# A change to a kernel

A Trainium2 kernel in raw Bass. Each change is traced through the code before it is run; then its result is given, and at the end why.

## The inputs

From the reference program:

~~~python
D_MODEL = 1024
BATCH = 1
SEQ = 512
DEPTH = 2
GRID_W = 64
CTX_LEN = 256
EPS = 1e-6
ADA_SCALE = 0.5
HEAD_DIM = 128
BLOCK = 128
A_Q_HEADS = 8
A_KV_HEADS = 2
A_REP = A_Q_HEADS // A_KV_HEADS
WINDOW = 128
B_Q_HEADS = 8
B_KV_HEADS = 2
B_REP = B_Q_HEADS // B_KV_HEADS
ROPE_THETA = 10000.0
A_Q = A_Q_HEADS * HEAD_DIM
A_KV = A_KV_HEADS * HEAD_DIM
B_Q = B_Q_HEADS * HEAD_DIM
B_KV = B_KV_HEADS * HEAD_DIM
ATTN_SPLITS = [A_Q, A_KV, A_KV, A_Q, B_Q, B_KV, B_KV, B_Q]
ATTN_IN = sum(ATTN_SPLITS)
ATTN_WIDTH = A_Q + B_Q
D_INNER = 2 * D_MODEL
SSM_HEAD_DIM = 64
SSM_HEADS = D_INNER // SSM_HEAD_DIM
SSM_GROUPS = 8
D_STATE = 128
D_CONV = 3
SSM_CHUNK = 128
CONV_DIM = D_INNER + 2 * SSM_GROUPS * D_STATE
SSM_SPLITS = [D_INNER, CONV_DIM, 2 * SSM_HEADS]
SSM_IN = sum(SSM_SPLITS)
kernel_name = "hybrid_ctx_prefix_attn_ssd_backbone"
_drawn_inputs = setup_inputs
def setup_inputs(seed: int = 0) -> dict:
    key = jax.random.key(seed)
    ks = jax.random.split(key, 24)
    na = (DEPTH + 1) // 2
    ns = DEPTH // 2
    nrm = lambda k, shape, scale: jax.random.normal(k, shape, jnp.float32) * scale
    dt0 = jnp.exp(jax.random.uniform(ks[16], (ns, 2, SSM_HEADS), jnp.float32, math.log(1e-3), math.log(1e-1)))
    return {
        "x": nrm(ks[0], (BATCH, SEQ, D_MODEL), 1.0),
        "c": nrm(ks[1], (BATCH, D_MODEL), 1.0),
        "ctx": nrm(ks[2], (BATCH, CTX_LEN, D_MODEL), 1.0),
        "c_ctx": nrm(ks[3], (D_MODEL,), 1.0),
        "w_ada": nrm(ks[4], (DEPTH, D_MODEL, 3 * D_MODEL), ADA_SCALE * D_MODEL ** -0.5),
        "b_ada": nrm(ks[5], (DEPTH, 3 * D_MODEL), 0.01),
        "norm_pre": 1.0 + nrm(ks[6], (DEPTH, D_MODEL), 0.05),
        "norm_post": 1.0 + nrm(ks[7], (DEPTH, D_MODEL), 0.05),
        "attn_w_in": nrm(ks[8], (na, D_MODEL, ATTN_IN), D_MODEL ** -0.5),
        "attn_w_out": nrm(ks[9], (na, ATTN_WIDTH, D_MODEL), ATTN_WIDTH ** -0.5),
        "attn_sink": nrm(ks[10], (na, A_Q_HEADS), 0.5),
        "attn_q_norm": 1.0 + nrm(ks[11], (na, HEAD_DIM), 0.05),
        "attn_k_norm": 1.0 + nrm(ks[12], (na, HEAD_DIM), 0.05),
        "ssm_w_in": nrm(ks[13], (ns, D_MODEL, SSM_IN), D_MODEL ** -0.5),
        "ssm_conv_w": nrm(ks[14], (ns, D_CONV, CONV_DIM), D_CONV ** -0.5),
        "ssm_conv_b": nrm(ks[15], (ns, CONV_DIM), 0.01),
        "ssm_dt_bias": dt0 + jnp.log(-jnp.expm1(-dt0)),
        "ssm_a_log": jnp.log(jax.random.uniform(ks[17], (ns, 2, SSM_HEADS), jnp.float32, 1.0, 16.0)),
        "ssm_d": 1.0 + nrm(ks[18], (ns, SSM_HEADS), 0.1),
        "ssm_norm": 1.0 + nrm(ks[19], (ns, D_INNER), 0.05),
        "ssm_w_out": nrm(ks[20], (ns, D_INNER, D_MODEL), D_INNER ** -0.5),
    }
def setup_inputs(seed=0):
    import zlib
    import numpy as np
    out = dict(_drawn_inputs(seed))
    spreads = {}
    factors = {'b_ada': 2.812,
     'norm_post': 2.793,
     'attn_sink': 8.0,
     'attn_q_norm': 8.0,
     'attn_k_norm': 8.0,
     'ssm_conv_b': 8.0,
     'ssm_d': 4.044,
     'ssm_norm': 4.054}
    for name, (base, spread) in spreads.items():
        noise = np.random.default_rng([zlib.crc32(name.encode()), seed]).standard_normal(out[name].shape)
        drawn = base * np.exp(spread * noise) if base else spread * noise
        out[name] = __import__('jax').numpy.asarray(drawn.astype(out[name].dtype))
    for name, factor in factors.items():
        out[name] = (out[name] * factor).astype(out[name].dtype)
    return out
~~~

## The kernel

This version passes the check below. Parts that the changes do not touch are left out, as marked.

~~~python
import concourse.bass as bass
from concourse import mybir
from contextlib import ExitStack
P = 128
D_MODEL, SEQ, CTX = 1024, 512, 256
TOK = CTX + SEQ
TT = TOK // P
CT = CTX // P
KT = D_MODEL // P
EPS = 1e-6
HEADS = 16
GROUPS = 4
SCALE = P ** -0.5
NR = 4
ADA = 3 * KT
ADA_EARLY = 2 * KT
MASKED = -float(2 ** 100)
SSM_GROUPS = 8
# ... lines 19 to 25 left out
    at, where = 0, {}
# ... lines 27 to 31 left out
COLS, NCOLS = column_places()
# ... lines 33 to 38 left out
def build(nc, io):
    f32, f32r = mybir.dt.float32, mybir.dt.float32r
    ALU, ACT, AX = mybir.AluOpType, mybir.ActivationFunctionType, mybir.AxisListType
    PE_, V_, A_, G_ = nc.tensor, nc.vector, nc.scalar, nc.gpsimd
    ds = bass.ds
    keep = ExitStack()
    def sbuf(stack, name, shape, dt=f32):
        return stack.enter_context(nc.sbuf_tensor(name, shape, dt))
    def psum(name, shape):
        return keep.enter_context(nc.psum_tensor(name, shape, f32))
    def sem(name):
        return keep.enter_context(nc.semaphore(name))
    def f(ap):
        return ap.bitcast(f32)
    wraw = sbuf(keep, "wraw", [P, NR, KT, P])
    whi = sbuf(keep, "whi", [P, 2, KT, P], f32r)
    wlo = sbuf(keep, "wlo", [P, 2, KT, P], f32r)
    cols = sbuf(keep, "cols", [P, NCOLS])
    ident = sbuf(keep, "ident", [P, P])
    identr = sbuf(keep, "identr", [P, P], f32r)
    ones = sbuf(keep, "ones", [P, P])
# ... lines 60 to 65 stand in the diff
    rstd = sbuf(keep, "rstd", [P, 4, 8])
    half = sbuf(keep, "half", [P, 8])
    nothing = sbuf(keep, "nothing", [P, 1])
    gcolx = sbuf(keep, "gcolx", [P, 2, KT, 2])
    psL = [psum("psL0", [P, 512]), psum("psL1", [P, 512])]
    psC = psum("psC", [P, 512])
    psS = psum("psS", [P, 1024])
    psT = psum("psT", [P, 1024])
# ... lines 74 to 86 stand in the diff
        costab = sbuf(s, "costab", [P, SEQ])
        sintab = sbuf(s, "sintab", [P, SEQ])
# ... lines 89 to 95 left out
        QR = sbuf(s, "QR", [P, TOK])
# ... lines 97 to 99 left out
        Qhi = sbuf(s, "Qhi", [P, 2, TOK], f32r)
        Qlo = sbuf(s, "Qlo", [P, 2, TOK], f32r)
# ... lines 102 to 109 left out
        eall = sbuf(s, "eall", [P, 2])
        rinv = sbuf(s, "rinv", [P, 2])
# ... lines 112 to 117 stand in the diff
    with ExitStack() as s:
        Yparts = sbuf(s, "Yparts", [P, HEADS, 2, TOK], f32r)
        Yhi, Ylo = Yparts[:, :, 0, :], Yparts[:, :, 1, :]
        Yraw = X1[:, :, :].rearrange("p t d -> p (t d)")[:, 2 * D_MODEL:2 * D_MODEL + 2 * TOK].rearrange(
# ... lines 122 to 134 left out
    at = 0
# ... lines 136 to 184 left out
    ph = ExitStack()
    X2 = sbuf(ph, "X2", [P, TT, D_MODEL])
    with ExitStack() as s:
        Y1raw = sbuf(s, "Y1raw", [P, 2, SEQ])
# ... lines 189 to 191 left out
        grow1 = sbuf(s, "grow1", [P, D_MODEL])
        junk3 = sbuf(s, "junk3", [P, 512])
        dg1 = sbuf(s, "dg1", [P, KT, P])
    s_small_loaded = sem("small_loaded")
    s_x_loaded = [sem(f"x_loaded{t}") for t in range(TT // 2)]
# ... lines 197 to 206 stand in the diff
    s_x_transposed, s_h_scaled, s_h_hi, s_h_lo = sem("x_transposed"), sem("h_scaled"), sem("h_hi"), sem("h_lo")
    s_q_ctx_proj, s_q_lat_proj, s_g_ctx_proj, s_g_lat_proj = sem("q_ctx_proj"), sem("q_lat_proj"), sem("g_ctx_proj"), sem("g_lat_proj")
    s_rope_step = sem("rope_step")
    s_q_hi, s_q_lo = sem("q_hi"), sem("q_lo")
    s_qk_square_sums, s_qk_variance, s_qk_rstd = sem("qk_square_sums"), sem("qk_variance"), sem("qk_rstd")
# ... lines 212 to 217 left out
    s_late_modulation_columns = sem("late_modulation_columns")
    s_y_loaded = [sem(f"y_loaded{i}") for i in range(2)]
    s_y_hi, s_y_lo = sem("y_hi"), sem("y_lo")
    s_out_half, s_out_evacuated, s_out_squares = sem("out_half"), sem("out_evacuated"), sem("out_squares")
    s_gate_columns, s_gate_diag, s_gate_rows_out = sem("gate_columns"), sem("gate_diag"), sem("gate_rows_out")
# ... lines 223 to 228 left out
    s_tanh_ctx, s_tanh_lat, s_gate_ctx, s_gate_lat = sem("tanh_ctx"), sem("tanh_lat"), sem("gate_ctx"), sem("gate_lat")
# ... lines 230 to 239 stand in the diff
    W_OUT1 = W_SSM + 6 * SSM_GROUPS
    USES_SSM = [n + 2 * KT // NR for n in USES_OUT0]
    TRI_STEPS = 11
    Q_OUT1 = W_OUT1 - W_SSM
    USES_OUT1 = [n + Q_OUT1 // 3 for n in USES_SSM[:3]] + [USES_SSM[3] + 1]
# ... lines 245 to 253 stand in the diff
        return psC[:, kind * CTX:(kind + 1) * CTX]
    def col(name, i=0, n=1):
        a = COLS[name][0] + i
        return cols[:, a:a + n]
# ... lines 258 to 273 left out
    s_y_chunk, s_y_off_scaled, s_y_diag_d, s_y_off_sum, s_y_sum = sem("y_chunk"), sem("y_off_scaled"), sem("y_diag_d"), sem("y_off_sum"), sem("y_sum")
# ... lines 275 to 281 stand in the diff
    s_cb_done, s_y_off_done = sem("cb_done"), sem("y_off_done")
# ... lines 283 to 289 left out
    def bcast2(ap, n):
        return ap.unsqueeze(2).broadcast_to([P, n, 2])
    block = keep.enter_context(nc.Block())
    @block.sync
# ... lines 294 to 299 stand in the diff
            sp.dma_start(wraw[:, u % 2], io["w_in"][u]).then_inc(s_raw_weights_loaded[u % 2], 16)
        for k in range(KT):
            for n in (2 * k, 2 * k + 1):
                sp.dma_start(ada[:, n], io["w_ada"][n]).then_inc(s_ada_pair_loaded[k], 16)
# ... lines 304 to 306 left out
        sp.wait_ge(s_h_lo, KT)
# ... lines 308 to 322 stand in the diff
                sp.dma_start(wraw[:, c], io["w_in"][NW_KV + 2 * j + c]).then_inc(s_raw_weights_loaded[c], 16)
        def y_store(j, par):
            sp.wait_ge(s_y_gated, 3 * j + 3)
# ... lines 326 to 342 stand in the diff
        sp.wait_ge(s_pv_done, 3 * HEADS)
        sp.wait_ge(s_y_gated, 3 * HEADS)
        for c in range(NR, 2 * KT):
            if c == KT + NR:
                sp.wait_ge(s_y_lo, HEADS)
                for t in range(TT):
                    sp.dma_start(X1[:, t, :], io["xc"][t]).then_inc(s_x_reloaded, 16)
            sp.wait_ge(s_weight_lo, W_OUT0 + c - NR + 1)
            sp.dma_start(wraw[:, c % NR], io["w_out0"][c]).then_inc(s_raw_weights_loaded[c % NR], 16)
        sp.wait_ge(s_weight_lo, W_OUT0 + 2 * KT)
# ... lines 353 to 406 left out
    def due(s, light, heavy):
        for hs in range(GROUPS):
            if s == hs * BLOCKS + (heavy if hs == GROUPS - 1 else light):
                return hs
        return None
# ... lines 412 to 422 left out
    def free_hi_lo(eng, w, par, tile):
# ... lines 424 to 427 left out
        else:
            eng.wait_ge((s_q_lat_proj, s_g_lat_proj)[par], tile)
    @block.scalar
    def _(act):
        def weight_hi(tile, par, slot, use):
            w = 2 * tile + par
            act.wait_ge(s_raw_weights_loaded[slot], 16 * use)
            free_hi_lo(act, w, par, tile)
# ... lines 436 to 453 stand in the diff
            A_.activation(HS0[:, k % 2, 0:CTX], ps[:, 0:CTX], ACT.Identity, bias=mod[:, k, 1:2],
# ... lines 455 to 460 stand in the diff
                act.wait_ge(s_q_lo, e)
            if norm:
                A_.activation(SQ[:, 0:CTX], ctx_bank(e, 0), ACT.Square)
            A_.activation(QR[:, 0:CTX], ctx_bank(e, 0), ACT.Identity, scale=scale).then_inc(s_q_ctx_evacuated, 1)
        def q_lat(e, norm, scale):
            act.wait_ge(s_q_lat_proj, e + 1)
            if norm:
                A_.activation(SQ[:, CTX:TOK], psL[0][:, :], ACT.Square)
            A_.activation(QR[:, CTX:TOK], psL[0][:, :], ACT.Identity, scale=scale).then_inc(s_q_lat_evacuated, 1)
# ... lines 470 to 478 left out
        for g in range(GROUPS):
            norm = g >= 2
            scale = col("k_norm") if norm else 1.0
# ... lines 482 to 658 left out
        def conv_tanh(g, i, first=False):
# ... lines 660 to 782 left out
        def y1_load(k):
# ... lines 784 to 790 stand in the diff
            A_.activation(whi[:, (W_OUT1 + i) % 2], wraw[:, i % NR], ACT.Copy).then_inc(s_weight_hi, 1)
# ... lines 792 to 794 left out
        for nh in range(2):
            for c in range(KT):
# ... lines 797 to 799 left out
                if nh == 0:
# ... lines 801 to 807 stand in the diff
                if nh == 0 and c == 5:
                    act.wait_ge(s_gate1_rows, KT)
                    A_.activation(grow1[:], psT[:, :], ACT.Copy).then_inc(s_gate1_rows_out, 1)
# ... lines 811 to 815 left out
    @block.vector
# ... lines 817 to 848 stand in the diff
            x = QR[:, CTX:TOK]
# ... lines 850 to 854 left out
            V_.tensor_tensor(x, T1[:], T2[:], ALU.add).then_inc(s_rope_step, 1)
        def variance(u, factor=1.0):
            dve.wait_ge(s_qk_square_sums, u + 1)
            V_.tensor_scalar(vq[:], psV[:, 0:TT], factor / P, factor * EPS, ALU.mult,
                             ALU.add).then_inc(s_qk_variance, 1)
        def gate(e, par, part):
# ... lines 861 to 864 left out
            else:
                dve.wait_ge(s_tanh_lat, e + 1)
                V_.scalar_tensor_tensor(SG[:, par, CTX:TOK], TH[:, CTX:TOK], 1.0, psL[1][:, :], ALU.add,
                                        ALU.mult).then_inc(s_gate_lat, 1)
# ... lines 869 to 883 stand in the diff
            if g >= 2:
                dve.wait_ge(s_k_rstd_rows, g - 1)
                dve.wait_ge(s_rope_step, g + 1)
# ... lines 887 to 895 stand in the diff
                skip = lambda hs: hs is None or (last and hs == GROUPS - 1)
                tile = lambda hs: GROUPS + GROUPS * r + hs + 1
                if not skip(hs := due(s, 5, 6)):
                    gate(tile(hs), (hs + 1) % 2, 0)
                if not skip(hs := due(s, 6, 8)):
                    gate(tile(hs), (hs + 1) % 2, 1)
                if s < SLOTS:
# ... lines 903 to 906 left out
                    V_.reduce_max(smax[:, p], psS[:, a:TOK], AX.X).then_inc(s_score_max, 1)
                    dve.wait_ge(s_score_max, n + 1)
                    if banded:
                        V_.tensor_scalar(nmax[:, p], smax[:, p], -SCALE, nsink[:, ds(2 * r + hs, 1)], ALU.mult,
                                         ALU.min).then_inc(s_neg_max, 1)
                    else:
                        if b == 0:
# ... lines 914 to 919 stand in the diff
                        dve.wait_ge(s_sink_exp, 2 * BLOCKS * r + s + 1)
                        dve.wait_ge(s_probs, n + 1)
                        V_.tensor_tensor(eall[:, p], esum[:, p], esink[:, p], ALU.add).then_inc(s_denominator, 1)
# ... lines 923 to 932 left out
                if 1 <= s <= SLOTS:
# ... lines 934 to 937 left out
                    V_.tensor_tensor(PTlo[:, a // P:TT, q], psT[:, a:TOK].rearrange("p (t q) -> p t q", q=P),
                                     f(PThi[:, a // P:TT, q]), ALU.subtract).then_inc(s_probs_t_lo, 1)
                if s >= 3 and s % 2:
                    pair = (s - 3) // 2
                    hs, q = pair // PAIRS, pair % PAIRS
                    dve.wait_ge(s_pv_done, PAIRS * GROUPS * r + pair + 1)
                    if q == 0:
                        dve.wait_ge(s_y_stored, 16 * (GROUPS * r + hs + 1))
                    V_.tensor_tensor(Yst[:, hs % 2, q * 2 * P:(q + 1) * 2 * P], psV[:, 0:2 * P],
# ... lines 947 to 964 stand in the diff
                if u >= KT:
# ... lines 966 to 972 stand in the diff
            dve.wait_ge(s_y_hi, k + 1)
            V_.tensor_tensor(Ylo[:, k, :], Yraw[:, k % 2, :], f(Yhi[:, k, :]), ALU.subtract).then_inc(s_y_lo, 1)
            if k in (7, 11):
                gate_diag(0, (k - 7) // 4, 0)
        def out_first_half(layer, yo):
            n = OUT_TILES[layer]
            for t in range(n):
                dve.wait_ge(s_out_half, OUT_HALF[layer] + t + 1)
# ... lines 981 to 1012 left out
        V_.scalar_tensor_tensor(gain[:, 1], mod[:, ADA + KT:ADA + 2 * KT, :], 1.0, bcast2(col("pre", KT, KT), KT),
                                ALU.add, ALU.mult).then_inc(s_gain_columns, 1)
# ... lines 1015 to 1212 left out
    def _(pool):
# ... lines 1214 to 1218 left out
        G_.affine_select(out=ident[:], in_=ident[:], compare_op=ALU.not_equal, fill=1.0, base=0,
                         pattern=[[-1, P]], channel_multiplier=1).then_inc(s_constants_made, 1)
        pool.wait_ge(s_constants_made, 3)
        G_.tensor_copy(identr[:], ident[:]).then_inc(s_constants_made, 1)
        def inv_sqrt(dst, src, n, done):
            G_.tensor_tensor(dst, src, half[:, 0:n], ALU.pow).then_inc(done, 1)
        def weight_lo(w, par, slot):
            pool.wait_ge(s_weight_hi, w + 1)
            G_.tensor_tensor(wlo[:, par], wraw[:, slot], f(whi[:, par]), ALU.subtract).then_inc(s_weight_lo, 1)
# ... lines 1228 to 1235 stand in the diff
            G_.memset(T2[:, m * P:(m + 1) * P], 0.0).then_inc(s_band_masks, 1)
            pool.wait_ge(s_band_masks, 3 * m + 1)
            G_.affine_select(out=T2[:, m * P:(m + 1) * P], in_=T2[:, m * P:(m + 1) * P], compare_op=ALU.is_ge,
                             fill=MASKED, base=0, pattern=[[sign, P]], channel_multiplier=-sign).then_inc(s_band_masks, 1)
            pool.wait_ge(s_band_masks, 3 * m + 2)
            G_.tensor_copy(maskr[:, m, :], T2[:, m * P:(m + 1) * P]).then_inc(s_band_masks, 1)
# ... lines 1242 to 1270 stand in the diff
        for w in range(W_OUT0 + 2, W_OUT0 + 2 * KT):
            weight_lo(w, w % 2, (w - W_OUT0) % NR)
        def out_rstd(layer):
            for t in range(OUT_TILES[layer]):
                pool.wait_ge(s_variance, OUT_VAR[layer] + t + 2)
                inv_sqrt(rstd[:, 1 + 2 * layer, t:t + 1], vvar[:, 1 + 2 * layer, t:t + 1], 1, s_rstd)
        out_rstd(0)
        for b, (t0, t1) in enumerate(NORM_BATCHES):
            pool.wait_ge(s_variance, TT + 3 + b)
# ... lines 1280 to 1349 left out
        def weighted(g, i):
            if i >= 2:
                pool.wait_ge(s_x_weighted_lo, STEPS * g + i - 1)
            for d, u in ((0, FWD[i]), (1, BWD[i])):
                done = G_.tensor_tensor(by_head(xw[:, i % 2, d * GW:(d + 1) * GW], HD), by_head(xt[:, u, :], HD),
# ... lines 1355 to 1368 left out
    def _(pe):
# ... lines 1370 to 1374 left out
        def project(e, kind, part, k0, k1, w, done):
            par = kind
            toks = slice(0, CTX) if part == 0 else slice(CTX, TOK)
            out = ctx_bank(e, kind) if part == 0 else psL[kind][:, :]
            shared = isinstance(e, int) and e == 0 and part == 0 and kind == 1
            for i in range(k0, k1):
                k, m = divmod(i, 3)
                a = (whi, whi, wlo)[m][:, par, k, :]
                b = (hhi, hlo, hhi)[m][:, k, toks]
                last = PE_.matmul(out, a, b, start=i == 0 and not shared, stop=i == 3 * KT - 1, skip_group_check=True)
                if i == 3 * KT - 1:
                    last.then_inc(done, 1)
# ... lines 1387 to 1406 left out
        def tile_ready(w):
            pe.wait_ge(s_weight_hi, w + 1)
            pe.wait_ge(s_weight_lo, w + 1)
# ... lines 1410 to 1425 left out
        def finish_kv(g):
# ... lines 1427 to 1436 left out
            if g >= 2:
                pe.wait_ge(s_k_rstd_diag, g - 1)
                pe.wait_ge(s_v_lo, g + 1)
                for t in range(TT):
# ... lines 1441 to 1476 stand in the diff
            project_tile(e, 1, 2 * e + 1)
        def scores(r, s):
# ... lines 1479 to 1481 left out
            if b == 0:
                pe.wait_ge(s_q_lo, GROUPS + GROUPS * r + hs + 1)
# ... lines 1484 to 1487 left out
            if hi > lo:
# ... lines 1489 to 1491 left out
                if banded and i >= 1:
                    PE_.matmul(psS[:, a:a + P], identr[:], maskr[:, 0, :], start=False, stop=i == LT - 1,
                               skip_group_check=True)
                if banded and i < LT - 1:
                    PE_.matmul(psS[:, SEQ - P:SEQ], identr[:], maskr[:, 1, :], start=False, stop=True,
                               skip_group_check=True)
# ... lines 1498 to 1507 left out
        def values(r, pair):
            hs, q = pair // PAIRS, pair % PAIRS
            p = PAIRS * GROUPS * r + pair
            pe.wait_ge(s_probs_t_lo, 2 * p + 2)
            if pair:
# ... lines 1513 to 1523 stand in the diff
                (lo0, hi0, a0), (lo1, hi1, a1) = window(b, hs < 2), window(b + 1, hs < 2)
                slot = lambda kt, lo, a: a // P + kt - lo
                for kt in range(min(lo0, lo1), max(hi0, hi1)):
                    in0, in1 = lo0 <= kt < hi0, lo1 <= kt < hi1
                    if in0 and in1 and slot(kt, lo0, a0) == slot(kt, lo1, a1):
# ... lines 1529 to 1818 left out
def kernel(**inputs):
# ... lines 1820 to 1824 left out
    def tiles(w, columns):
        w = w[:, columns].reshape(KT, P, -1, P)
        return np.ascontiguousarray(w.transpose(2, 1, 0, 3))
# ... lines 1828 to 1857 left out
    for g in range(SSM_GROUPS):
        x = [tiles(wi, 2048 + 256 * g + np.arange(256)), tiles(wi, 4096 + P * g + np.arange(P)),
             tiles(wi, 5120 + P * g + np.arange(P))]
# ... lines 1861 to 1875 stand in the diff
        "w_dt": wi[:, 6144:6208].reshape(KT, P, 64).transpose(1, 0, 2),
        "w_out1": out_chunks(a["ssm_w_out"][0]),
        "cos": np.concatenate([cos, cos]), "sin": np.concatenate([sin, -sin]),
# ... lines 1879 to 1881 left out
    io = {k[3:]: nc.dram_tensor(k, v.shape, f32, kind="ExternalInput").ap() for k, v in arrays.items()}
    io["out"] = nc.dram_tensor("out", (LT, P, D_MODEL), f32, kind="ExternalOutput").ap()
    io["y_spill"] = nc.dram_tensor("y_spill", (HEADS, P, TOK), f32, kind="Internal").ap()
    io["x1_spill"] = nc.dram_tensor("x1_spill", (LT, P, D_MODEL), f32, kind="Internal").ap()
    io["y1_spill"] = nc.dram_tensor("y1_spill", (SSM_GROUPS, P, 2, SEQ), f32, kind="Internal").ap()
# ... lines 1887 to 1889 left out
~~~

## The check

Each version is built for the chip and then run in the instruction-level simulator with its race detector on. The run must end, and the outputs must be finite and agree with the reference within bounds. A version can fail by a data race, a semaphore race, a deadlock, NaN or inf, wrong values, a read of memory that it has not written, or a refusal by the build. The simulator fills memory that was never written with NaN and refuses most reads of bytes that still belong to an earlier tile.

## Change 1, to the kernel above

~~~diff
--- before.py
+++ after.py
@@ -60,6 +60,8 @@
     mod = sbuf(keep, "mod", [P, 2 * ADA, 2])
     csilu = sbuf(keep, "csilu", [P, KT, 2])
     cth = sbuf(keep, "cth", [P, KT, 2])
+    modp = sbuf(keep, "modp", [P, GROUPS, 2])
+    scale1 = sbuf(keep, "scale1", [P, KT])
     gain = sbuf(keep, "gain", [P, 2, KT, 2])
     ssq = sbuf(keep, "ssq", [P, 4, 8])
     vvar = sbuf(keep, "vvar", [P, 4, 8])
@@ -74,13 +76,14 @@
     psV = psum("psV", [P, 512])
     tok_bank = [psL[0][:, :], psL[1][:, :], psC[:, :], psS[:, 0:512], psS[:, 512:1024], psV[:, :]]
     ph = ExitStack()
+    crow = sbuf(ph, "crow", [P, 2, D_MODEL])
     hhi = sbuf(ph, "hhi", [P, KT, TOK], f32r)
     hlo = sbuf(ph, "hlo", [P, KT, TOK], f32r)
     with ExitStack() as s:
         X0 = sbuf(s, "X0", [P, TT, D_MODEL])
         HS0 = sbuf(s, "HS0", [P, 2, TOK])
         ada = sbuf(s, "ada", [P, ADA_EARLY, KT, P])
-        junk0 = sbuf(s, "junk0", [P, 3, D_MODEL])
+        junk0 = sbuf(s, "junk0", [P, 2, D_MODEL])
     with ExitStack() as s:
         rowt = sbuf(s, "rowt", [P, 8])
         nsink = sbuf(s, "nsink", [P, 8])
@@ -112,6 +115,7 @@
         vq = sbuf(s, "vq", [P, TT])
         rq = sbuf(s, "rq", [P, 2, TT])
         dgk = sbuf(s, "dgk", [P, TT, P])
+        junkm = sbuf(s, "junkm", [P, 1, D_MODEL])
     ph.close()
     ph = ExitStack()
     X1 = sbuf(ph, "X1", [P, TT, D_MODEL])
@@ -197,10 +201,10 @@
     s_raw_weights_loaded = [sem(f"raw_weights_loaded{i}") for i in range(NR)]
     s_constants_made = sem("constants_made")
     s_weight_hi, s_weight_lo, s_weight_used = sem("weight_hi"), sem("weight_lo"), sem("weight_used")
-    s_modulation_tile_done = sem("modulation_tile_done")
+    s_shift_tile_done, s_shift_columns = sem("shift_tile_done"), sem("shift_columns")
+    s_modulation_sum, s_silu_rows = sem("modulation_sum"), sem("silu_rows")
     s_ada_pair_loaded = [sem(f"ada_pair_loaded{k}") for k in range(KT)]
     s_silu_c_step = sem("silu_c_step")
-    s_modulation_columns = sem("modulation_columns")
     s_gain_columns = sem("gain_columns")
     s_sum_of_squares, s_variance, s_rstd = sem("sum_of_squares"), sem("variance"), sem("rstd")
     s_x_normed = sem("x_normed")
@@ -230,10 +234,15 @@
     NW_KV = 2 * GROUPS
     W_HEAD0 = NW_KV
     W_OUT0 = NW_KV + 2 * HEADS
-    LATE = 2 * ADA - ADA_EARLY
-    assert LATE == 2 * HEADS
+    PE_SHIFTS = KT - 2
+    EARLY_SUMS = 2 * (ADA_EARLY - PE_SHIFTS)
+    LATE_GATES = 2 * KT
+    GATE_SUMS = 3 * KT
+    def gate_sums(n):
+        return EARLY_SUMS + (2 * n if n <= KT else KT + n)
+    HEAD_SUMS = gate_sums(LATE_GATES)
     USES_HEAD0 = NW_KV // 2
-    USES_OUT0 = [USES_HEAD0 + HEADS] * 2 + [HEADS] * 2
+    USES_OUT0 = [USES_HEAD0 + HEADS] * 2 + [(LATE_GATES + HEADS) // 2] * 2
     STORED = 32
     W_DT = W_OUT0 + 2 * KT
     W_SSM = W_DT + 1
@@ -245,9 +254,8 @@
     BLOCKS = TT
     PAIRS = TT // 2
     SLOTS = GROUPS * BLOCKS
-    MODS = 2 * P
-    def mod_bank(first, n):
-        return psV[:, MODS + 2 * first:MODS + 2 * (first + n)].rearrange("p (a v) -> p a v", v=2)
+    def shift_bank(k):
+        return (psV[:, :], psL[0][:, :], psL[1][:, :])[k // 2][:, 2 * (k % 2):2 * (k % 2) + 2]
     def ctx_bank(e, kind):
         if kind and isinstance(e, int) and 0 < e < GROUPS:
             return psS[:, 0:CTX]
@@ -275,7 +283,6 @@
     s_x_d, s_y_gated1, s_y_squares, s_y_variance, s_y_rstd, s_y_normed = (sem("x_d"), sem("y_gated1"), sem("y_squares"), sem("y_variance"),
                                           sem("y_rstd"), sem("y_normed"))
     s_y_transposed, s_y_out, s_y1_stored = sem("y_transposed"), sem("y_out"), sem("y1_stored")
-    s_y1_loaded = [sem(f"y1_loaded{i}") for i in range(2)]
     s_gate1_diag, s_gate1_rows, s_gate1_rows_out, s_x1_reloaded = sem("gate1_diag"), sem("gate1_rows"), sem("gate1_rows_out"), sem("x1_reloaded")
     s_z_weight_used, s_conv_ctx_step, s_conv_lat_step, s_b_tokens_lo, s_halved_columns = (sem("z_weight_used"), sem("conv_ctx_step"), sem("conv_lat_step"),
                                        sem("b_tokens_lo"), sem("halved_columns"))
@@ -294,6 +301,8 @@
     def _(sp):
         sp.dma_start(csilu[:], io["cvec"]).then_inc(s_small_loaded, 16)
         sp.dma_start(cols[:], io["cols"]).then_inc(s_small_loaded, 16)
+        for v in range(2):
+            sp.dma_start(crow[:, v], io["crow"][v].partition_broadcast(P)).then_inc(s_small_loaded, 16)
         for t in range(TT):
             sp.dma_start(X0[:, t, :], io["xc"][t]).then_inc(s_x_loaded[t // 2], 16)
         def w_in_load(u):
@@ -308,15 +317,26 @@
         sp.dma_start(costab[:], io["cos"]).then_inc(s_tables_loaded, 16)
         sp.dma_start(sintab[:], io["sin"]).then_inc(s_tables_loaded, 16)
         sp.dma_start(rowt[:], io["rows"][ROWS["sink"][0]:ROWS["sink"][1]].partition_broadcast(P)).then_inc(s_tables_loaded, 16)
-        def late_loads(j):
-            for v in range(2):
-                if not (isinstance(j, int) and j == 0):
-                    sp.wait_ge(s_modulation_tile_done, ADA_EARLY + 2 * j + v - 1)
-                sp.dma_start(wraw[:, 2 + v], io["w_ada_late"][2 * j + v]).then_inc(s_raw_weights_loaded[2 + v], 16)
-        late_loads(0)
+        def gate_load(n):
+            if n >= 2:
+                sp.wait_ge(s_modulation_sum, gate_sums(n - 1))
+            sp.dma_start(wraw[:, 2 + n % 2], io["w_ada_late"][n]).then_inc(s_raw_weights_loaded[2 + n % 2], 16)
+        gate_load(0)
+        gate_load(1)
         for u in range(2, 2 * GROUPS + 2):
             sp.wait_ge(s_weight_lo, u - 1)
             w_in_load(u)
+            if u < 2 * GROUPS:
+                gate_load(2 * u - 2)
+                gate_load(2 * u - 1)
+        for n in range(4 * GROUPS - 2, LATE_GATES):
+            gate_load(n)
+        def head_tile_load(j, par):
+            if isinstance(j, int) and j < 2:
+                sp.wait_ge(s_modulation_sum, gate_sums(LATE_GATES - 1 + j))
+            else:
+                sp.wait_ge(s_modulation_sum, HEAD_SUMS + 2 * (j - 1))
+            sp.dma_start(wraw[:, 2 + par], io["w_ada_late"][LATE_GATES + j]).then_inc(s_raw_weights_loaded[2 + par], 16)
         def head_loads(j):
             for c in range(2):
                 sp.wait_ge(s_weight_lo, W_HEAD0 + 2 * (j - 1) + c + 1)
@@ -326,17 +346,18 @@
             sp.wait_ge(s_y_stored, 16 * j + STORED)
             sp.dma_start(io["y_spill"][j], Yst[:, par, :]).then_inc(s_y_stored, 16)
         head_loads(1)
+        head_tile_load(0, 0)
+        head_tile_load(1, 1)
         with sp.Fori(0, (HEADS - 2) // 2) as i:
             for e in range(2):
                 head_loads(2 * i + 2 + e)
-                late_loads(2 * i + 1 + e)
+                head_tile_load(2 * i + 2 + e, e)
                 y_store(2 * i + e, e)
-        late_loads(HEADS - 1)
         for c in range(2):
             sp.wait_ge(s_weight_lo, W_OUT0 - 2 + c + 1)
             sp.dma_start(wraw[:, c], io["w_out0"][c]).then_inc(s_raw_weights_loaded[c], 16)
         for c in range(2, NR):
-            sp.wait_ge(s_modulation_tile_done, ADA_EARLY + LATE - NR + c + 1)
+            sp.wait_ge(s_modulation_sum, HEAD_SUMS + 2 * (HEADS - NR + c + 1))
             sp.dma_start(wraw[:, c], io["w_out0"][c]).then_inc(s_raw_weights_loaded[c], 16)
         y_store(HEADS - 2, 0)
         y_store(HEADS - 1, 1)
@@ -436,18 +457,23 @@
             A_.activation(whi[:, par], wraw[:, slot], ACT.Copy).then_inc(s_weight_hi, 1)
         act.wait_ge(s_small_loaded, 32)
         A_.activation(cth[:], csilu[:], ACT.Tanh, scale=0.5).then_inc(s_silu_c_step, 1)
-        for t in range(0, TT, 2):
+        A_.activation(junk0[:], crow[:], ACT.Tanh, scale=0.5).then_inc(s_silu_rows, 1)
+        for t in range(TT):
             act.wait_ge(s_x_loaded[t // 2], 32)
-            A_.activation(hhi[:, 2 * t // 2:2 * t // 2 + 2, 0:512], X0[:, t, :].rearrange("p (a b) -> p a b", a=2), ACT.Square,
-                          accum_out=ssq[:, 0, t:t + 1]).then_inc(s_sum_of_squares, 1)
+            A_.activation((hhi, hlo)[t % 2][:, t - t % 2:t - t % 2 + 2, 0:512], X0[:, t, :].rearrange("p (a b) -> p a b", a=2),
+                          ACT.Square, accum_out=ssq[:, 0, t:t + 1]).then_inc(s_sum_of_squares, 1)
         act.wait_ge(s_rstd, 1)
-        for t in range(0, TT, 2):
+        for t in range(TT):
             A_.activation(X0[:, t, :], X0[:, t, :], ACT.Copy, scale=rstd[:, 0, t:t + 1]).then_inc(s_x_normed, 1)
         for w in range(2):
             weight_hi(0, w, w, 1)
-        for k in range(KT):
+        def shift_columns(k):
+            act.wait_ge(s_shift_tile_done, k + 1)
+            A_.activation(mod[:, k, :], shift_bank(k), ACT.Identity, bias=col("b_ada", k), scale=0.5).then_inc(s_shift_columns, 1)
+        def h_scaled(k):
             act.wait_ge(s_x_transposed, k + 1)
             act.wait_ge(s_gain_columns, k + 1)
+            act.wait_ge(s_shift_columns, min(k + 1, PE_SHIFTS))
             if k >= 2:
                 act.wait_ge(s_h_lo, k - 1)
             ps = (psS, psT)[k % 2]
@@ -455,6 +481,16 @@
                           scale=gain[:, 0, k, 1:2])
             A_.activation(HS0[:, k % 2, CTX:TOK], ps[:, CTX:TOK], ACT.Identity, bias=mod[:, k, 0:1],
                           scale=gain[:, 0, k, 0:1]).then_inc(s_h_scaled, 1)
+        for k in range(2):
+            act.wait_ge(s_shift_tile_done, 2)
+            shift_columns(k)
+        h_scaled(0)
+        h_scaled(1)
+        for k in range(2, PE_SHIFTS):
+            act.wait_ge(s_shift_tile_done, 2 * (k // 2) + 2)
+            shift_columns(k)
+        for k in range(2, KT):
+            h_scaled(k)
         def q_ctx(e, norm, scale):
             act.wait_ge(s_q_ctx_proj, e + 1)
             if not (isinstance(e, int) and e == 0):
@@ -784,7 +820,7 @@
             if k >= 2:
                 act.wait_ge(s_y_lo, HEADS + k - 1)
             act.wait_ge(s_y1_stored, 16 * (k // 2 + 1) + 16)
-            act.dma_start(Y1raw[:, k % 2, :], io["y1_spill"][k // 2, :, k % 2, :]).then_inc(s_y1_loaded[k % 2], 16)
+            act.dma_start(Y1raw[:, k % 2, :], io["y1_spill"][k // 2, :, k % 2, :]).then_inc(s_y_loaded[k % 2], 16)
         def out1_hi(i):
             act.wait_ge(s_raw_weights_loaded[i % NR], 16 * (USES_OUT1[i % NR] + i // NR + 1))
             chunk_done(act, 1, i - 2)
@@ -801,7 +837,7 @@
                     for k in (2 * c, 2 * c + 1):
                         if k == 10:
                             act.wait_ge(s_y1_stored, 16 * SSM_GROUPS + 16)
-                        act.wait_ge(s_y1_loaded[k % 2], 16 * (k // 2 + 1))
+                        act.wait_ge(s_y_loaded[k % 2], 16 * (HEADS // 2 + k // 2 + 1))
                         A_.activation(Y1hi[:, k, :], Y1raw[:, k % 2, :], ACT.Copy).then_inc(s_y_hi, 1)
                         if 1 <= k < HEADS - 1:
                             y1_load(k + 1)
@@ -817,32 +853,51 @@
     def _(dve):
         dve.wait_ge(s_silu_c_step, 1)
         V_.scalar_tensor_tensor(csilu[:], cth[:], 1.0, csilu[:], ALU.add, ALU.mult).then_inc(s_silu_c_step, 1)
-        for t in range(1, TT, 2):
-            dve.wait_ge(s_x_loaded[t // 2], 32)
-            V_.tensor_tensor_reduce(out=junk0[:, t // 2], in0=X0[:, t, :], in1=X0[:, t, :], scale=1.0, scalar=0.0,
-                                    op0=ALU.mult, op1=ALU.add, accum_out=ssq[:, 0, t:t + 1]).then_inc(s_sum_of_squares, 1)
-        dve.wait_ge(s_sum_of_squares, TT)
-        V_.tensor_scalar(vvar[:, 0, 0:TT], ssq[:, 0, 0:TT], 1.0 / D_MODEL, EPS, ALU.mult, ALU.add).then_inc(s_variance, 1)
-        def modulation_columns(k):
-            dve.wait_ge(s_modulation_tile_done, 2 * k + 2)
-            V_.scalar_tensor_tensor(mod[:, k:ADA_EARLY:KT, :], mod_bank(0, ADA_EARLY)[:, k:ADA_EARLY:KT, :], 0.5,
-                                    bcast2(col("b_ada", 0, ADA_EARLY)[:, k:ADA_EARLY:KT], 2), ALU.mult,
-                                    ALU.add).then_inc(s_modulation_columns, 1)
-            dve.wait_ge(s_modulation_columns, k + 1)
-            V_.scalar_tensor_tensor(gain[:, 0, k, :], mod[:, KT + k, :], 1.0, col("pre", k).broadcast_to([P, 2]),
+        dve.wait_ge(s_silu_rows, 1)
+        V_.scalar_tensor_tensor(crow[:], junk0[:], 1.0, crow[:], ALU.add, ALU.mult).then_inc(s_silu_rows, 1)
+        V_.tensor_scalar(scale1[:], col("b_ada", KT, KT), 1.0, None, ALU.add).then_inc(s_silu_rows, 1)
+        dve.wait_ge(s_silu_rows, 3)
+        def tile_sum(n, tile, v, to, junk):
+            bufs = junk.shape[1]
+            if n >= bufs:
+                dve.wait_ge(s_modulation_sum, n - bufs + 1)
+            V_.tensor_tensor_reduce(out=junk[:, n % bufs], in0=tile.rearrange("p a b -> p (a b)"), in1=crow[:, v, :], scale=0.5,
+                                    scalar=0.0, op0=ALU.mult, op1=ALU.add, accum_out=to).then_inc(s_modulation_sum, 1)
+        def early_sums(k):
+            dve.wait_ge(s_ada_pair_loaded[k], 32)
+            n = 2 * k if k <= PE_SHIFTS else 2 * PE_SHIFTS + 4 * (k - PE_SHIFTS)
+            for v in range(2):
+                tile_sum(n + v, ada[:, 2 * k + 1], v, mod[:, KT + k, v:v + 1], junk0)
+            if k >= PE_SHIFTS:
+                for v in range(2):
+                    tile_sum(n + 2 + v, ada[:, 2 * k], v, mod[:, k, v:v + 1], junk0)
+                dve.wait_ge(s_modulation_sum, n + 4)
+                V_.tensor_scalar(mod[:, k, :], mod[:, k, :], col("b_ada", k), None, ALU.add)
+            dve.wait_ge(s_modulation_sum, n + 2)
+            V_.scalar_tensor_tensor(gain[:, 0, k, :], mod[:, KT + k, :], scale1[:, k:k + 1], col("pre", k).broadcast_to([P, 2]),
                                     ALU.add, ALU.mult).then_inc(s_gain_columns, 1)
-        modulation_columns(0)
-        dve.wait_ge(s_rstd, 1)
-        for t in range(1, TT, 2):
-            V_.tensor_scalar(X0[:, t, :], X0[:, t, :], rstd[:, 0, t:t + 1], None, ALU.mult).then_inc(s_x_normed, 1)
-        modulation_columns(1)
-        for k in range(KT):
+        def h_split(k):
             dve.wait_ge(s_h_scaled, k + 1)
             V_.tensor_copy(hhi[:, k, :], HS0[:, k % 2, :]).then_inc(s_h_hi, 1)
             dve.wait_ge(s_h_hi, k + 1)
             V_.tensor_tensor(hlo[:, k, :], HS0[:, k % 2, :], f(hhi[:, k, :]), ALU.subtract).then_inc(s_h_lo, 1)
-            if k + 2 < KT:
-                modulation_columns(k + 2)
+        def weight_lo(w, par, slot):
+            dve.wait_ge(s_weight_hi, w + 1)
+            V_.tensor_tensor(wlo[:, par], wraw[:, slot], f(whi[:, par]), ALU.subtract).then_inc(s_weight_lo, 1)
+        early_sums(0)
+        dve.wait_ge(s_sum_of_squares, TT)
+        V_.tensor_scalar(vvar[:, 0, 0:TT], ssq[:, 0, 0:TT], 1.0 / D_MODEL, EPS, ALU.mult, ALU.add).then_inc(s_variance, 1)
+        for k in range(1, 5):
+            early_sums(k)
+        weight_lo(0, 0, 0)
+        weight_lo(1, 1, 1)
+        h_split(0)
+        early_sums(5)
+        h_split(1)
+        early_sums(6)
+        early_sums(7)
+        for k in range(2, KT):
+            h_split(k)
         H2 = P // 2
         def rope(e):
             dve.wait_ge(s_q_lat_evacuated, e + 1)
@@ -869,15 +924,24 @@
         dve.wait_ge(s_band_masks, 6)
         dve.wait_ge(s_tables_loaded, 48)
         V_.tensor_scalar(nsink[:], rowt[:], -1.0, None, ALU.mult).then_inc(s_late_modulation_columns, 1)
+        def gate_tile(n):
+            dve.wait_ge(s_raw_weights_loaded[2 + n % 2], 16 * (n // 2 + 1))
+            at = ADA_EARLY + n if n < KT else ADA + 2 * KT + n - KT
+            for v in range(2 if n < KT else 1):
+                tile_sum(gate_sums(n) + v, wraw[:, 2 + n % 2], v, mod[:, at, v:v + 1], junkm)
         for g in range(GROUPS):
             vals = slice(g * P, (g + 1) * P)
             rope(g)
+            weight_lo(2 * g + 2, 0, 0)
+            gate_tile(4 * g)
+            gate_tile(4 * g + 1)
             if g >= 2:
                 variance(g - 2)
                 dve.wait_ge(s_qk_rstd, g - 1)
                 for t in range(TT):
                     last = V_.tensor_scalar(dgk[:, t, :], ident[:], rq[:, g % 2, t:t + 1], None, ALU.mult)
                 last.then_inc(s_k_rstd_diag, 1)
+            weight_lo(2 * g + 3, 1, 1)
             dve.wait_ge(s_v_hi, g + 1)
             V_.tensor_tensor(Vlo[:, :, vals], psT[:, 0:TOK].rearrange("p (t d) -> p t d", t=TT),
                              f(Vhi[:, :, vals]), ALU.subtract).then_inc(s_v_lo, 1)
@@ -887,9 +951,31 @@
                 V_.tensor_tensor(QR[:], QR[:], psT[:, 0:TOK], ALU.mult).then_inc(s_k_normed, 1)
             dve.wait_ge(s_q_hi, g + 1)
             V_.tensor_tensor(Klo[:, g, :], QR[:], f(Khi[:, g, :]), ALU.subtract).then_inc(s_q_lo, 1)
+            gate_tile(4 * g + 2)
+            gate_tile(4 * g + 3)
+        def q_lo(e, par):
+            dve.wait_ge(s_q_hi, e + 1)
+            V_.tensor_tensor(Qlo[:, par, :], QR[:], f(Qhi[:, par, :]), ALU.subtract).then_inc(s_q_lo, 1)
         rope(GROUPS)
         gate(GROUPS, 0, 0)
+        q_lo(GROUPS, 0)
         gate(GROUPS, 0, 1)
+        for c in range(2):
+            weight_lo(W_HEAD0 + 2 + c, c, c)
+        dve.wait_ge(s_modulation_sum, HEAD_SUMS)
+        V_.tensor_tensor(mod[:, ADA_EARLY:ADA, :], mod[:, ADA_EARLY:ADA, :], bcast2(col("b_ada", ADA_EARLY, KT), KT), ALU.add)
+        V_.tensor_tensor(mod[:, ADA + 2 * KT:2 * ADA, 0:1], mod[:, ADA + 2 * KT:2 * ADA, 0:1],
+                         col("b_ada", ADA + 2 * KT, KT).unsqueeze(2), ALU.add).then_inc(s_late_modulation_columns, 1)
+        def head_tile(r, hs, v):
+            j = 2 * (GROUPS * r + hs) + v
+            if v == 0:
+                dve.wait_ge(s_raw_weights_loaded[2 + hs % 2], 16 * (LATE_GATES // 2 + hs // 2 + 1) + 16 * 2 * r)
+                if hs == 0 and not (isinstance(r, int) and r == 0):
+                    dve.wait_ge(s_late_modulation_columns, r + 2)
+            dve.wait_ge(s_modulation_sum, HEAD_SUMS + j)
+            V_.tensor_tensor_reduce(out=junkm[:, 0], in0=wraw[:, 2 + hs % 2].rearrange("p a b -> p (a b)"), in1=crow[:, v, :],
+                                    scale=0.5, scalar=0.0, op0=ALU.mult, op1=ALU.add,
+                                    accum_out=modp[:, hs, v:v + 1]).then_inc(s_modulation_sum, 1)
         def attention(r, last):
             for s in range(SLOTS + 3):
                 n = SLOTS * r + s
@@ -914,6 +1000,12 @@
                             dve.wait_ge(s_qk_rstd, 2 * r + hs + 1)
                         V_.tensor_scalar(nmax[:, p], smax[:, p], rq[:, hs % 2, b:b + 1], -1.0, ALU.mult,
                                          ALU.mult).then_inc(s_neg_max, 1)
+                    if b in (0, 2):
+                        head_tile(r, hs, b // 2)
+                if not skip(hs := due(s, 7, 8)):
+                    weight_lo(W_HEAD0 + 2 * (GROUPS * r + hs + 2) + 1, 1, 1)
+                if not skip(hs := due(s, 5, 6)):
+                    weight_lo(W_HEAD0 + 2 * (GROUPS * r + hs + 2), 0, 0)
                 if s < SLOTS:
                     hs, b = s // BLOCKS, s % BLOCKS
                     if hs < 2:
@@ -947,18 +1039,20 @@
                                      SG[:, hs % 2, q * 2 * P:(q + 1) * 2 * P], ALU.mult).then_inc(s_y_gated, 1)
                 if not skip(hs := due(s, 4, 5)) and (hs + 1) % GROUPS >= 2:
                     variance(2 * r + hs + 1, P)
+                if not skip(hs := due(s, 4, 5)):
+                    q_lo(tile(hs), (hs + 1) % 2)
                 if s == SLOTS + 1:
-                    n = 2 * GROUPS
-                    dve.wait_ge(s_modulation_tile_done, ADA_EARLY + n * (r + 1))
-                    V_.scalar_tensor_tensor(mod[:, ds(ADA_EARLY + n * r, n), :], mod_bank(0, n), 0.5,
-                                            bcast2(cols[:, ds(ADA_EARLY + n * r + COLS["b_ada"][0], n)], n), ALU.mult,
-                                            ALU.add).then_inc(s_late_modulation_columns, 1)
+                    dve.wait_ge(s_modulation_sum, HEAD_SUMS + 2 * GROUPS * (r + 1))
+                    at = ADA + GROUPS * r
+                    V_.tensor_tensor(mod[:, ds(at, GROUPS), :], modp[:],
+                                     bcast2(cols[:, ds(at + COLS["b_ada"][0], GROUPS)], GROUPS), ALU.add).then_inc(s_late_modulation_columns, 1)
         with dve.Fori(0, HEADS // GROUPS - 1) as r:
             attention(r, False)
         attention(HEADS // GROUPS - 1, True)
         def gate_columns(layer):
-            V_.tensor_tensor(gcolx[:, layer], mod[:, layer * ADA + 2 * KT:layer * ADA + 3 * KT, :],
-                             bcast2(col("post", layer * KT, KT), KT), ALU.mult).then_inc(s_gate_columns, 1)
+            n = 2 - layer
+            V_.tensor_tensor(gcolx[:, layer, :, 0:n], mod[:, layer * ADA + 2 * KT:layer * ADA + 3 * KT, 0:n],
+                             col("post", layer * KT, KT).unsqueeze(2).broadcast_to([P, KT, n]), ALU.mult).then_inc(s_gate_columns, 1)
         def gate_diag(layer, v, first):
             for k in range(KT):
                 u = first + v * KT + k
@@ -966,7 +1060,7 @@
                     dve.wait_ge(s_gate_diag_used, u - KT + 1)
                 V_.tensor_scalar(dg[:, k, :], ident[:], gcolx[:, layer, k, v:v + 1], None,
                                  ALU.mult).then_inc(s_gate_diag, 1)
-        dve.wait_ge(s_late_modulation_columns, 1 + HEADS // GROUPS)
+        dve.wait_ge(s_late_modulation_columns, 2 + HEADS // GROUPS)
         gate_columns(0)
         dve.wait_ge(s_gate_columns, 1)
         for k in range(HEADS):
@@ -1228,8 +1322,6 @@
         pool.wait_ge(s_y_stored, STORED)
         pool.wait_ge(s_variance, 1)
         inv_sqrt(rstd[:, 0, 0:TT], vvar[:, 0, 0:TT], TT, s_rstd)
-        weight_lo(0, 0, 0)
-        weight_lo(1, 1, 1)
         pool.wait_ge(s_h_lo, KT)
         for m in range(2):
             sign = 1 - 2 * m
@@ -1242,29 +1334,14 @@
         def qk_rstd(u, par):
             pool.wait_ge(s_qk_variance, u + 1)
             inv_sqrt(rq[:, par, :], vq[:], TT, s_qk_rstd)
-        def q_lo(e, par):
-            pool.wait_ge(s_q_hi, e + 1)
-            G_.tensor_tensor(Qlo[:, par, :], QR[:], f(Qhi[:, par, :]), ALU.subtract).then_inc(s_q_lo, 1)
-        for g in range(GROUPS):
-            weight_lo(2 * g + 2, 0, 0)
-            weight_lo(2 * g + 3, 1, 1)
-            if g >= 2:
-                qk_rstd(g - 2, g % 2)
-        q_lo(GROUPS, 0)
-        for c in range(2):
-            weight_lo(W_HEAD0 + 2 + c, c, c)
+        for g in range(2, GROUPS):
+            qk_rstd(g - 2, g % 2)
         def attention(r, last):
             for s in range(SLOTS + 3):
                 n = SLOTS * r + s
                 skip = lambda hs: hs is None or (last and hs == GROUPS - 1)
-                if not skip(hs := due(s, 4, 5)):
-                    q_lo(GROUPS + GROUPS * r + hs + 1, (hs + 1) % 2)
                 if not skip(hs := due(s, 5, 6)) and (hs + 1) % GROUPS >= 2:
                     qk_rstd(2 * r + hs + 1, (hs + 1) % 2)
-                if not skip(hs := due(s, 4, 5)):
-                    weight_lo(W_HEAD0 + 2 * (GROUPS * r + hs + 2), 0, 0)
-                if not skip(hs := due(s, 7, 8)):
-                    weight_lo(W_HEAD0 + 2 * (GROUPS * r + hs + 2) + 1, 1, 1)
         with pool.Fori(0, HEADS // GROUPS - 1) as r:
             attention(r, False)
         attention(HEADS // GROUPS - 1, True)
@@ -1441,36 +1518,38 @@
                     last = PE_.matmul(psT[:, t * P:(t + 1) * P], ones[:], dgk[:, t, :], start=True, stop=True,
                                       skip_group_check=True)
                 last.then_inc(s_k_rstd_rows, 1)
-        def modulate(tile, place):
-            for k in range(KT):
-                last = PE_.matmul(psV[:, MODS + 2 * place:MODS + 2 * place + 2], tile[:, k, :], csilu[:, k, :], start=k == 0,
-                                  stop=k == KT - 1, skip_group_check=True)
-            last.then_inc(s_modulation_tile_done, 1)
+        def shift_tile(k):
+            pe.wait_ge(s_ada_pair_loaded[k], 32)
+            for i in range(KT):
+                last = PE_.matmul(shift_bank(k), ada[:, 2 * k, i, :], csilu[:, i, :], start=i == 0, stop=i == KT - 1,
+                                  skip_group_check=True)
+            last.then_inc(s_shift_tile_done, 1)
+        def x_transposes(k):
+            ps = (psS, psT)[k % 2]
+            if k >= 2:
+                pe.wait_ge(s_h_scaled, k - 1)
+            for t in range(TT):
+                last = PE_.transpose(ps[:, t * P:(t + 1) * P], X0[:, t, k * P:(k + 1) * P], ident[:])
+            last.then_inc(s_x_transposed, 1)
         pe.wait_ge(s_silu_c_step, 2)
-        for k in range(KT + 1):
-            if k < KT:
-                pe.wait_ge(s_ada_pair_loaded[k], 32)
-                if k:
-                    pe.wait_ge(s_modulation_columns, k)
-                modulate(ada[:, 2 * k], k)
-                modulate(ada[:, 2 * k + 1], KT + k)
-                if k == 0:
-                    pe.wait_ge(s_x_normed, TT)
-                ps = (psS, psT)[k % 2]
-                if k >= 2:
-                    pe.wait_ge(s_h_scaled, k - 1)
-                for t in range(TT):
-                    last = PE_.transpose(ps[:, t * P:(t + 1) * P], X0[:, t, k * P:(k + 1) * P], ident[:])
-                last.then_inc(s_x_transposed, 1)
-            if k:
-                if k == 1:
-                    tile_ready(0)
-                    tile_ready(1)
-                pe.wait_ge(s_h_lo, k)
-                for kind in (1, 0) if k > 1 else (0, 1):
-                    project(0, kind, 0, 3 * k - 3, 3 * k, kind, (s_q_ctx_proj, s_g_ctx_proj)[kind])
-                for kind in range(2):
-                    project(0, kind, 1, 3 * k - 3, 3 * k, kind, (s_q_lat_proj, s_g_lat_proj)[kind])
+        for k in range(4):
+            shift_tile(k)
+        pe.wait_ge(s_x_normed, TT)
+        x_transposes(0)
+        x_transposes(1)
+        for k in range(4, PE_SHIFTS):
+            shift_tile(k)
+        tile_ready(0)
+        tile_ready(1)
+        pe.wait_ge(s_shift_columns, PE_SHIFTS)
+        for k in range(KT):
+            pe.wait_ge(s_h_lo, k + 1)
+            for kind in (1, 0) if k else (0, 1):
+                project(0, kind, 0, 3 * k, 3 * k + 3, kind, (s_q_ctx_proj, s_g_ctx_proj)[kind])
+            for kind in range(2):
+                project(0, kind, 1, 3 * k, 3 * k + 3, kind, (s_q_lat_proj, s_g_lat_proj)[kind])
+            if k + 2 < KT:
+                x_transposes(k + 2)
         for e in range(1, GROUPS + 1):
             project_tile(e, 0, 2 * e)
             finish_kv(e - 1)
@@ -1513,11 +1592,6 @@
                 pe.wait_ge(s_y_gated, p)
             if q == 1 and hs in (1, 2):
                 pe.wait_ge(s_qk_variance, 2 * r + hs + 2)
-            if pair == 0:
-                pe.wait_ge(s_late_modulation_columns, r + 1)
-            if q < 2:
-                pe.wait_ge(s_raw_weights_loaded[2 + q], 16 * (GROUPS * r + hs + 1))
-                modulate(wraw[:, 2 + q], 2 * hs + q)
             todo = [(c, SEQ // P + c, 0, 2) for c in range(CT)]
             if q:
                 b = 2 * q
@@ -1861,15 +1935,21 @@
         z = wi[:, 256 * g:256 * g + 256].reshape(2, 4, P, 256).transpose(0, 2, 1, 3).reshape(2, P, KT, P)
         ssm += x + [z]
     early = (np.arange(2)[None, :, None] * D_MODEL + np.arange(KT)[:, None, None] * P + np.arange(P)).reshape(-1)
+    rows = [a["w_ada"][l].T.reshape(-1, P, KT, P) for l in range(2)]
+    early_tiles = tiles(a["w_ada"][0], early)
+    for k in range(KT):
+        early_tiles[2 * k + 1] = rows[0][KT + k]
+        if k >= KT - 2:
+            early_tiles[2 * k] = rows[0][k]
     arrays = {
         "xc": np.concatenate([a["ctx"][0], a["x"][0]]).reshape(TT, P, D_MODEL),
         "cvec": np.stack([colvec(a["c"][0]), colvec(a["c_ctx"])], -1),
         "cols": np.concatenate(columns, 1),
         "rows": np.concatenate([a["attn_sink"][0][sinks], a["ssm_a_log"][0].reshape(-1),
                                 a["ssm_dt_bias"][0].reshape(-1), a["ssm_d"][0]]),
-        "w_ada": tiles(a["w_ada"][0], early),
-        "w_ada_late": np.concatenate([tiles(a["w_ada"][0], 2 * D_MODEL + np.arange(D_MODEL)),
-                                      tiles(a["w_ada"][1], np.arange(3 * D_MODEL))]),
+        "crow": np.stack([a["c"][0], a["c_ctx"]]),
+        "w_ada": early_tiles,
+        "w_ada_late": np.concatenate([rows[0][2 * KT:], rows[1][2 * KT:], rows[1][:2 * KT]]),
         "w_in": tiles(a["attn_w_in"][0], order),
         "w_out0": out_chunks(a["attn_w_out"][0][rows_out]),
         "w_ssm": np.concatenate(ssm),
~~~

### Trace

1. Hunks in order.
 - New `modp`, `scale1`, `crow`, `junkm`; `junk0` shrinks from three rows to two.
 - `s_modulation_tile_done`, `s_modulation_columns` and `s_y1_loaded` go; `s_shift_tile_done`, `s_shift_columns`, `s_modulation_sum`, `s_silu_rows` come.
 - New constants `PE_SHIFTS`, `EARLY_SUMS`, `gate_sums`, `HEAD_SUMS`; `USES_OUT0` changes and `shift_bank` replaces `mod_bank`.
 - sync: two `crow` loads on `s_small_loaded`; `gate_load` and `head_tile_load` replace `late_loads`.
 - scalar: tanh of `crow`, all six squares, all six norms, `shift_columns`, `h_scaled`; the Y1 loads use `s_y_loaded`.
 - vector: modulation becomes `tensor_tensor_reduce` sums; `weight_lo` and `q_lo` arrive from gpsimd.
 - gpsimd loses that work. tensor: `shift_tile`, `x_transposes`, a new order; `modulate` goes.
 - host: `crow`, row-layout tiles.

2. Constants. `PE_SHIFTS` = 6; `EARLY_SUMS` = 2*(16-6) = 20; `LATE_GATES` = 16. `gate_sums(8)` = 36, `gate_sums(16)` = 20+8+16 = 44 = `HEAD_SUMS`. The tiles give 8 with two sums and 8 with one, 24 in all, and 20+24 = 44. `early_sums`: k=0..5 start at 0,2,..,10; k=6 starts at 12 and makes four; k=7 starts at 16 and ends at 20. These agree.

3. Slots 2 and 3. `gate_load(n)` for n≥2 waits `gate_sums(n-1)`, which is the end of tile n-2, the previous tenant of slot 2+n%2. Sixteen gate tiles give 8 uses per slot, sixteen head tiles 8 more: `(16+16)//2` = 16, as `USES_OUT0` now says. `head_tile_load(0)` waits `gate_sums(15)` = 43, the end of tile 14; load 1 waits 44. Load j≥2 waits 44+2(j-1), the end of head tile j-2. The reader waits `16*(8 + hs//2 + 1) + 32*r`: r=0, hs=0 gives 144, the ninth use; r=1 gives 176, the eleventh, right for head tile 4. Count closes.

4. The row sums. `tile_sum` at n≥bufs waits `n-bufs+1`, which frees the junk row written bufs sums earlier. For `junkm`, bufs=1 and n=20 waits 20. The operands are SBUF and the engine is VectorE. Scale 0.5 offsets the doubled silu `(tanh+1)*c`. The host tile `rows[l]` is a transposed row [P, KT, P] flattened to 1024 input channels, matching `crow` order.

5. Early shifts. Do two engines meet in a bank? Tiles 0,1 share `psV`, 2,3 `psL[0]`, 4,5 `psL[1]`. ACT waits `s_shift_tile_done` 2, 4 or 6 before reading a bank, so PE has finished its pair there. Projections wait `s_shift_columns` 6, after ACT's reads. Transposes 0 and 1 use `psS` and `psT`; later ones wait `s_h_scaled`. No conflict on these lines.

6. The shift for k=6,7: `V_.tensor_scalar(mod[:, k, :], ...)` carries no increment. ACT reads it after `s_gain_columns`, incremented by a later VectorE instruction. The Trainium skill gives ScalarE/VectorE queues as strict FIFO, so the increment follows that work.

7. The start of ScalarE's program. sync now issues
 `sp.dma_start(csilu[:], io["cvec"]).then_inc(s_small_loaded, 16)`,
 the same for `cols`, and for v=0,1
 `sp.dma_start(crow[:, v], ...partition_broadcast(P)).then_inc(s_small_loaded, 16)`.
 The total is 64, against 32 before. ScalarE still has `act.wait_ge(s_small_loaded, 32)`, followed by the tanh of `csilu` and then `A_.activation(junk0[:], crow[:], ACT.Tanh, scale=0.5)`. Is there a second wait, at 64, between the two? None is printed in that contiguous hunk. sync has no wait between the four DMAs, so all four are in flight together.

8. Can 32 be met by something other than `csilu` plus `cols`? The Trainium skill on DMA says that each engine posts its increments independently, that completion is not FIFO per issuing engine, and that two DMAs in flight sharing one semaphore let a wait pass on the later one's increments. Any mixture of the four DMAs reaching 32 releases this wait: for instance 16 posts of `cvec` with eight from `cols` and eight from `crow`. Before the change 32 was the full count and had one meaning. Now the wait is ambiguous on every schedule, and `csilu` and `cols` are no longer proven loaded either.

9. Consequence for `crow`. Even when the wait is met by the first two DMAs, nothing orders the ACTIVATE over `crow[:]` after the two broadcasts, each writing 128 × 4 KiB. Does the first tanh order it? It depends only on `csilu`. VectorE's later `scalar_tensor_tensor` into `crow` waits `s_silu_rows` 1, which comes from that same ACTIVATE, so it inherits the gap: a write over bytes a DMA may still write. An unordered read and a write follow from the same wait, with unwritten bytes possible.

10. Remaining places. Moving `s_y1_loaded` onto `s_y_loaded` adds `HEADS//2` = 8 uses per parity, and the wait becomes 16*(8 + k//2 + 1); the count fits. `s_weight_lo` is incremented by VectorE through `W_OUT0+1` (r=3, hs=2: 8+32 = `W_OUT0`) and by gpsimd from `W_OUT0+2`; gpsimd waits `s_weight_hi`, and the lines that hold that conversion back are left out, so this stays undecided and lies much later. The late gate biases come after the sum wait at `HEAD_SUMS`; `modp` is reused only after `s_late_modulation_columns` r+2, which matches one increment from `nsink`, one from the gate biases and one per round.

11. Forecast. The certain fault is the stale 32 on a semaphore that four unordered DMAs now raise to 64. It is met at ScalarE's first wait, before any compute. Two reports fit: the wait can be met by different increments, and the `crow` read races with its DMA. The wait is reached first, so a semaphore race is the likelier label, with the data race on `crow` close behind.

Verdict before the run: it fails with a semaphore race (chance of passing: 4 in 100).

### Result

The version failed with a semaphore race.

~~~text
SemaphoreRace: Activation (I-466) waits for semaphore $100 small_loaded >= 32, which can be met by SP (I-52) (incremented it to 16), SP (I-53) (incremented it to 32) and also by SP (I-53) (incremented it to 32), SP (I-54) (incremented it to 48): on hardware the wait may pass after either.
~~~

## Trying a fix

Step 8 names it: the wait for 32 on `small_loaded` counts I-52 and I-53 (`cvec`, `cols`), yet I-53 with I-54, the first `crow` row, also reaches it. The last `crow` load raises the total to 64, the only unambiguous count, so ScalarE's wait must ask for that.

~~~diff
--- before.py
+++ after.py
@@ -456,5 +456,5 @@
             free_hi_lo(act, w, par, tile)
             A_.activation(whi[:, par], wraw[:, slot], ACT.Copy).then_inc(s_weight_hi, 1)
-        act.wait_ge(s_small_loaded, 32)
+        act.wait_ge(s_small_loaded, 64)
         A_.activation(cth[:], csilu[:], ACT.Tanh, scale=0.5).then_inc(s_silu_c_step, 1)
         A_.activation(junk0[:], crow[:], ACT.Tanh, scale=0.5).then_inc(s_silu_rows, 1)
~~~

At 64 every one of the four loads has landed, so the wait has one meaning and the tanh of `crow` is ordered too; VectorE and TensorE inherit this through `s_silu_c_step` and `s_silu_rows`. No space or semaphore is added. The risks are a left-out wait still at 32 and a later fault, such as VectorE's moved `weight_lo` waiting on left-out ScalarE lines. The printed counts close, so passing is likelier than not. Chance of passing: 73 in 100.

The patched version passed the check.

The run confirms that 64 is the right count here: no left-out wait at 32 stopped the check, and the later `weight_lo` lines, on which the forecast guessed, raised no fault; the patched version was not run on a chip. The patch cures the fault and keeps all of the change. It gives up one overlap: the tanh of `csilu`, which does not read `crow`, now also waits for both `crow` loads.

## Why change 1 failed

The rule is the one on the Trainium skill's DMA page: DMAs in flight that share one semaphore can fill each other's count, and completion is not FIFO per issuing engine. In the kernel before the change only two loads raised `s_small_loaded`, so 32 was its full count and had one meaning. A chip would be exposed too: by that page the tanh could read `csilu` or `crow` before the data lands (not run).

The trace in hindsight. The forecast was right. Steps 7 and 8 decided it. Step 9's unordered read of `crow` is real by the code, but the message does not report it; the patched version removes it with the same 64. Step 10 left the `s_weight_lo` handover from VectorE to gpsimd open because of left-out lines; the patched version keeps that handover and passed in the simulator, which settles it for this check only.

To carry over. When a change adds DMAs to a semaphore that already has a waiter, recount the total and check, for each wait, that every increment it does not count is ordered after the wait or after the increments it counts. Where one is not, raise the wait to the full count or give the added DMAs a semaphore of their own.
